# A change to a kernel

A Trainium2 kernel in raw Bass. Each change is traced through the code before it is run; then its result is given, and at the end why.

## The inputs

From the reference program:

~~~python
D_MODEL = 2048
BATCH = 1
SEQ = 128
DEPTH = 1
DEC_BATCH = 1
DEC_SEQ = 512
PAST_LEN = 128
GRID_W = 64
HEAD_DIM = 128
N_DIFF_HEADS = 8
DIFF_QK_DIM = HEAD_DIM // 2
N_GQA_HEADS = 8
N_GQA_KV_HEADS = 2
GQA_GROUP = N_GQA_HEADS // N_GQA_KV_HEADS
MIX_WIDTH = (N_DIFF_HEADS + N_GQA_HEADS) * HEAD_DIM
DIFF_QK_W = N_DIFF_HEADS * 2 * DIFF_QK_DIM
DIFF_V_W = N_DIFF_HEADS * HEAD_DIM
GQA_Q_W = N_GQA_HEADS * HEAD_DIM
GQA_KV_W = N_GQA_KV_HEADS * HEAD_DIM
IN_PROJ_W = 2 * DIFF_QK_W + DIFF_V_W + GQA_Q_W + 2 * GQA_KV_W
N_EXPERTS = 16
CAPACITY_FACTOR = 2
D_EXPERT = D_MODEL // 2
Q_BLOCK = 128
ROPE_THETA = 10000.0
NORM_EPS = 1e-6
N_MOD = 6
kernel_name = "hybrid_diff_gqa_ec_diffusion_step"
~~~

The reference program's inputs, by name, type and shape:

~~~text
x_prompt: float32 [1, 128, 2048]
x_sample: float32 [1, 512, 2048]
c: float32 [1, 2048]
cache_diff_k: float32 [1, 1, 128, 8, 2, 64]
cache_diff_v: float32 [1, 1, 128, 8, 128]
cache_gqa_k: float32 [1, 1, 128, 2, 128]
cache_gqa_v: float32 [1, 1, 128, 2, 128]
c_ctx: float32 [2048]
norm1_g: float32 [1, 2048]
norm2_g: float32 [1, 2048]
w_mod: float32 [1, 2048, 12288]
b_mod: float32 [1, 12288]
w_in: float32 [1, 2048, 4608]
w_out: float32 [1, 2048, 2048]
diff_lambda_q1: float32 [1, 64]
diff_lambda_k1: float32 [1, 64]
diff_lambda_q2: float32 [1, 64]
diff_lambda_k2: float32 [1, 64]
diff_subln_g: float32 [1, 128]
gqa_q_norm_g: float32 [1, 128]
gqa_k_norm_g: float32 [1, 128]
w_router: float32 [1, 2048, 16]
w_expert_gate: float32 [1, 16, 2048, 1024]
w_expert_up: float32 [1, 16, 2048, 1024]
w_expert_down: float32 [1, 16, 1024, 2048]
final_norm_g: float32 [2048]
~~~

## The kernel

This version passes the check below. Parts that the changes do not touch are left out, as marked.

~~~python
import math
from contextlib import ExitStack
import numpy as np
import concourse.bass as bass
from concourse import mybir
from concourse.alu_op_type import AluOpType as ALU
F32 = mybir.dt.float32
F32R = mybir.dt.float32r
BF16 = mybir.dt.bfloat16
U32 = mybir.dt.uint32
ACT = mybir.ActivationFunctionType
AX = mybir.AxisListType.X
P = 128
D = 2048
KC = D // P
LAT, CTX = 512, 128
TOK = LAT + CTX
NT = TOK // P
TL = LAT // P
PAST = 128
NB = 512
HD = 128
DH, GH, KVH = 8, 8, 2
# ... lines 24 to 27 left out
NE = 16
DE = 1024
CL, CX = 2 * LAT // NE, 2 * CTX // NE
CAP = CL + CX
EPS = 1e-6
LAM_INIT = 0.8 - 0.6 * math.exp(-0.3 * 0)
GRID_W = 64
DQ = HD // 2
SLOT = 2048
HALF = 1024
RING_A, RING_B, RING_M, RING_O = 4, 2, 2, 4
# ... lines 39 to 44 left out
ROW_PAD = 16
# ... lines 46 to 84 left out
    at, after = {}, []
# ... lines 86 to 175 left out
XP = [s for s in STEPS if s[0] in ("cvec", "vectors", "bmod", "paired", "cache", "x", "rows", "cols")]
# ... lines 177 to 186 left out
def build(nc, a, rope, outs):
# ... lines 188 to 191 left out
    with ctx:
        def sb(name, shape, dt=F32):
            return ctx.enter_context(nc.sbuf_tensor(name, shape, dt))
# ... lines 195 to 202 stand in the diff
        H0 = 0
        L0 = H0 + KC * TOK
        Q0 = L0 + KC * TOK
        K0 = Q0 + HEADS * TOK
        R0 = K0 + (DH + KVH) * (TOK + PAST)
        W0 = R0 + RING_B * SLOT
        B0 = W0 + HI_B * HALF
        END = B0 + 6016
        M0 = Q0 + DH * TOK
        def rounded_views(stage, runs):
            views, at_word = {}, 0
            with ExitStack() as laid:
                for name, offset, count, words in sorted(runs, key=lambda r: r[1]):
                    if offset > at_word:
                        laid.enter_context(nc.sbuf_tensor(f"{stage}_below_{name}", [P, offset - at_word], F32R))
                    views[name] = [laid.enter_context(nc.sbuf_tensor(f"{stage}_{name}{i}", [P, words], F32R))
                                   for i in range(count)]
                    at_word = offset + count * words
            return views
        OUT_AT = [R0, R0 + SLOT, K0 + HI_D * HALF, K0 + HI_D * HALF + SLOT]
        E_LAST = W0 + 7040
        E_AT = [E_LAST, R0, L0, R0 + SLOT, L0 + SLOT, K0 + HI_D * HALF, L0 + 2 * SLOT, K0 + HI_D * HALF + SLOT,
                L0 + 3 * SLOT, L0 + 4 * SLOT, K0, Q0 + 4 * SLOT]
        assert len(E_AT) == RING_E and E_LAST + SLOT == END and K0 + SLOT <= OUT_AT[2] and OUT_AT[3] + SLOT <= R0
# ... lines 227 to 232 left out
        def at(off, *dims):
            v = arena[:, off:off + int(np.prod(dims))]
            if len(dims) == 2:
                v = v.rearrange("p (a b) -> p a b", a=dims[0])
            elif len(dims) == 3:
                v = v.rearrange("p (a b c) -> p a b c", a=dims[0], b=dims[1])
            elif len(dims) == 4:
                v = v.rearrange("p (a b c d) -> p a b c d", a=dims[0], b=dims[1], c=dims[2])
            return v
# ... lines 242 to 271 left out
        oT = at(L0, HEADS, TOK)
        x1 = at(Q0, NT, D)
        G1 = at(W0, 2, D)
        gtmp = at(W0 + 4096, NB)
        LATE_BUF = [E_LAST, E_LAST + NB, K0 + HI_D * HALF + 2 * SLOT]
        assert LATE_BUF[2] + NB <= R0
        late_acc = at(E_LAST + 2 * NB, 2, NB)
        g2rows = at(LATE_BUF[2], P)[0:2 * KC]
        junkD = at(W0 + 4608, NB // 2).bitcast(BF16)
        wr = at(W0 + 4864, KC, NE)
        wrm = at(W0 + 5120, 2, KC, NE)
        logit = at(W0 + 5632, NT, NE)
        aff = at(W0 + 5712, NT, NE)
        x1T = at(W0 + 5792, 2, 4 * P)
        assert W0 + 5792 + 8 * P <= E_LAST
        oT_hi, oT_lo = [parts_D["oT_hi"][i] for i in HI_AT], parts_D["oT_lo"]
        xs = at(H0, D + ROW_PAD)
        xsP = at(W0 + 4096, D)
        xstage = at(H0 + 2064, KC, CAP)
        xL = at(H0 + 3344, KC, CL)
        xC = at(H0 + 4368, KC, CXP)
        sgL = at(K0 + SLOT, NB)
        sgC = at(K0 + SLOT + NB, NB)
        hidL = at(OUT_AT[3] + SLOT, NB)
# ... lines 296 to 301 stand in the diff
        xrow_out = at(H0 + 8192, D)
        G2 = at(W0 + 2048, D)
        fgB = at(W0, D)
        junkF = at(R0, D)
        finals = [x1[:, t, :] for t in range(TL)] + [at(E_AT[0], D)]
        ident = sb("ident", [P, P])
# ... lines 308 to 312 left out
        pick = sb("pick", [P, 2, 32])
        modT = sb("modT", [P, 6, 2, KC])
        A1 = sb("A1", [P, 2, KC])
# ... lines 316 to 321 stand in the diff
        rstd = sb("rstd", [P, NT])
        ssg = sb("ssg", [P, NT, 4])
        rg = sb("rg", [P, NT, 4])
# ... lines 325 to 333 left out
        rstd2 = sb("rstd2", [P, NT])
        rstdP = sb("rstdP", [P, NT, ROW_PAD])
        cst2 = sb("cst2", [2, 2 * NE])
# ... lines 337 to 346 stand in the diff
        gcol = sb("gcol", [CAP, 1])
        ssf = sb("ssf", [P, NT])
        ssr, rrow = ms2[0:CAP, 0:2], ms2[0:CAP, 2:3]
        rf = sb("rf", [P, NT])
        ps = ctx.enter_context(nc.psum_tensor("ps", [P, 8 * 512], F32))
        def bank(i, n=1):
            return ps[:, 512 * i:512 * (i + n)]
# ... lines 354 to 441 left out
        route_ready = sem("route_ready")
        lexp_done = sem("lexp_done")
        route_turned = sem("route_turned")
        cols_ready = sem("cols_ready")
# ... lines 446 to 452 left out
        gathered = sem("gathered")
        xs_scaled = sem("xs_scaled")
        t1_done = sem("t1_done")
        t1_scaled = sem("t1_scaled")
        xsT_ready = sem("xsT_ready")
# ... lines 458 to 578 left out
        def _(sp):
# ... lines 580 to 583 left out
            def mod_chunk(n):
                where, s, _ = mod_slot(n)
# ... lines 586 to 594 left out
                for i in range(2):
                    src = w_mod_v[2 * j + i, :, 0:2 * D].rearrange("p (m q n) -> q p m n", m=2, q=4)[q]
                    sp.dma_start(quarter_views(n)[:, 2 * i:2 * i + 2, :], src).then_inc(mod_landed[s], 16)
# ... lines 598 to 607 left out
            def chunk_e(e, j):
                s = slot_e(j)
                if j < 16:
                    src = (wg_v, wu_v)[j % 2][bass.ds(e, 1), j // 2].rearrange("e p m -> (e p) m")
                    sp.dma_start(at(s, D), src).then_inc(xlanded[j % RING_E], 16)
                else:
                    src = wd_v[bass.ds(e, 1), j - 16].rearrange("e p n -> (e p) n")
                    sp.dma_start(at(s, D), src).then_inc(xlanded[j % RING_E], 16)
# ... lines 616 to 623 left out
            for cols, src in ((slice(DH * HD, VW), gv_d), (slice(0, NB), dv_d)):
                sp.dma_start(V[:, 0:TL, cols], src[0:LAT, :].rearrange("(t p) c -> p t c", p=P)).then_inc(v_in, 16)
                sp.dma_start(V[:, NT, cols], src[LAT:TOK, :]).then_inc(v_in, 16)
# ... lines 627 to 676 left out
        def _(pe):
# ... lines 678 to 682 left out
            for step in STEPS:
                kind = step[0]
                if kind == "cvec":
                    pe.wait_ge(c_in, 32)
                    b = xp_bank(transposes_before(step))
                    pe.transpose(b[:, 0:32], vrows[:, :], ident[0:32, 0:32]).then_inc(xp_done, 1)
                elif kind == "vectors":
                    pe.wait_ge(small_in, 16 * N_SMALL)
                    b = xp_bank(transposes_before(step))
                    pe.transpose(b[:, 0:33], grows[:, :], ident[0:33, 0:33]).then_inc(xp_done, 1)
                elif kind == "bmod":
                    b = xp_bank(transposes_before(step))
                    pe.transpose(b[:, 0:96], brows[:, :], ident[0:96, 0:96]).then_inc(xp_done, 1)
# ... lines 696 to 700 left out
                elif kind == "cache":
# ... lines 702 to 704 left out
                    for h in range(4 if step[1] < 2 else 2):
                        src = cdk_rows[:, HD * (4 * step[1] + h):HD * (4 * step[1] + h + 1)] if step[1] < 2 \
# ... lines 707 to 709 left out
                elif kind == "cols":
                    pe.wait_ge(mod_copied, step[1] + 1)
                    b = xp_bank(transposes_before(step))
                    for g in range(4):
                        cols = mstage[:, P * g:P * (g + 1)] if step[1] < 4 else by_pairs(mstage)[:, g // 2, g % 2, :]
                        mm = pe.transpose(b[:, P * g:P * (g + 1)], cols, ident[:, :])
                    mm.then_inc(xp_done, 1)
                elif kind == "x":
                    _, t, g = step
# ... lines 719 to 724 left out
                elif kind == "mod":
# ... lines 726 to 733 left out
                    for c in range(4):
# ... lines 735 to 738 left out
                        mm = pe.matmul(bank(5)[32 * c:32 * (c + 1), :], x, w, start=(k == 0), stop=(k == size - 1),
                                       skip_group_check=True)
# ... lines 741 to 752 left out
                elif kind == "projk":
                    _, blk, k = step
                    o = ORDER.index(blk)
                    u = 8 * o + k // 2
                    _, w_hi, w_lo = half_b(u)
# ... lines 758 to 772 left out
                elif kind == "rows":
                    _, blk, t = step
# ... lines 775 to 782 left out
            def four_scored(u):
                _, _, comps, _, _, _ = unit(u)
                qs, ks = slice(P * TL, P * NT), slice(LAT + PAST, LAT + PAST + CTX)
                for i, j in enumerate(four_heads(u)):
                    for c in range(comps):
                        rows = slice(0, HD) if comps == 1 else slice(DQ * c, DQ * (c + 1))
# ... lines 789 to 791 left out
            def scores(u):
                t, j, comps, keys, kh, _ = unit(u)
# ... lines 794 to 799 left out
                k0 = 0
# ... lines 801 to 805 left out
                for n, (c, lo, hi) in enumerate(parts):
                    if n == 3:
                        pe.wait_ge(tail_scored, TAILS[u])
                    rows = slice(0, HD) if comps == 1 else slice(DQ * c, DQ * (c + 1))
# ... lines 810 to 814 left out
            def prob_transposes(u):
                t, j, comps, keys, _, _ = unit(u)
# ... lines 817 to 829 left out
            def values(u):
                t, j, comps, keys, kh, _ = unit(u)
# ... lines 832 to 881 left out
            def raw_transposes(n, t):
# ... lines 883 to 886 left out
                rows = by_pairs(x1[:, t, NB * n:NB * (n + 1)])
# ... lines 888 to 890 left out
            def router(n, t):
                i = NT * n + t
                pe.wait_ge(rt_taken, i + 1)
                for c in range(4):
                    k = 4 * n + c
                    mm = pe.matmul(bank(7)[:, NE * t:NE * (t + 1)], x1T[:, i % 2, P * c:P * (c + 1)],
                                   wrm[:, 0 if t < TL else 1, k, :], start=False, stop=(n == 3 and c == 3),
                                   skip_group_check=True)
                mm.then_inc(logits_done, 1)
            turn = []
            for i in range(32):
                n, h = i // 8, i % 8
                _, w_hi, w_lo = half_d(i)
# ... lines 904 to 908 left out
                for t, j in turns:
# ... lines 910 to 914 left out
                    ts, cs = slice(P * t, P * (t + 1)), slice(NB * j, NB * (j + 1))
# ... lines 916 to 935 left out
                if i == 30:
                    pe.wait_ge(g2_ready, 1)
                    pe.wait_ge(rt_taken, 3 * NT)
                    pe.transpose(bank(6)[0:2 * KC, 0:P], g2T.rearrange("p v k -> p (v k)"), ident[:, :]).then_inc(g2_turned, 1)
# ... lines 940 to 958 left out
                turn.append((3, t))
                router(*turn.pop(0))
            while turn:
# ... lines 962 to 984 stand in the diff
                for q in range(4):
                    mm = pe.matmul(bank(b)[32 * q:32 * q + 32, :], rows[:, 32 * (q % 2):32 * (q % 2) + 32], w_pair[q // 2],
                                   start=start, stop=stop, skip_group_check=True)
                return mm
            def context_round(b, rows, w_four, start, stop):
                for q in range(4):
                    mm = pe.matmul(bank(b)[32 * q:32 * q + 32, :], rows, w_four[q], start=start, stop=stop,
                                   skip_group_check=True)
# ... lines 993 to 1012 left out
                return latent_round(4 + n, hTL[:, f % 4, f // 4, :], (w[n], w[n + 2]), f == 0, f == 7)
            def context_down(f):
                return context_round(6, hTC[:, f % 4, f // 4, :], quarters(f), f == 0, f == 7)
# ... lines 1016 to 1028 stand in the diff
                latent_pair(e, 6)
                latent_pair(e, 7).then_inc(lat_done, 1)
                context_pair(6, 0)
                context_pair(6, 1)
# ... lines 1033 to 1035 left out
                for b in range(4):
                    mm = pe.transpose(bank(3)[:, P * b:P * (b + 1)], hidL[:, P * b:P * (b + 1)], ident[:, :])
# ... lines 1038 to 1047 left out
                for b in range(4):
                    mm = pe.transpose(bank(7)[:, 2 * CXP * b:2 * CXP * (b + 1)], hidC[0:2 * CXP, P * b:P * (b + 1)],
                                      ident[0:2 * CXP, 0:2 * CXP])
# ... lines 1051 to 1065 left out
        def _(act):
# ... lines 1067 to 1071 left out
            def block_out(b):
# ... lines 1073 to 1076 left out
                for t in range(NT):
# ... lines 1078 to 1081 left out
                    if former:
                        act.wait_ge(xp_done, transposes_before(("rows", former[-1], t)) + 1)
# ... lines 1084 to 1094 left out
            for step in STEPS:
                kind = step[0]
                if kind == "lam":
                    act.wait_ge(lam_sum, 1)
                    act.activation(lame[:, :], lams[:, :], ACT.Exp).then_inc(lam_exp, 1)
# ... lines 1100 to 1105 left out
                elif kind == "x" and step[2] % 2 == 0:
                    _, t, g = step
# ... lines 1108 to 1111 left out
                elif kind == "modcopy":
                    mi = step[1]
                    act.wait_ge(mod_done, mi + 1)
                    if mi > 0 and GROUPS[mi - 1] != 2:
                        act.wait_ge(xp_done, transposes_before(("cols", mi - 1)) + 1)
# ... lines 1117 to 1119 left out
                elif kind == "split":
                    u = step[1]
                    raw, w_hi, _ = half_b(u)
# ... lines 1123 to 1137 left out
                elif kind == "rows":
                    _, blk, t = step
# ... lines 1140 to 1157 left out
            def exps(u):
                t, j, comps, keys, _, scale = unit(u)
# ... lines 1160 to 1170 left out
            def take_ot(i, b):
# ... lines 1172 to 1175 left out
                src = b.rearrange("p (h t) -> p h t", h=4)
                if r < 2:
                    act.activation(dst, src, ACT.Copy, scale=sublnT[:, 0:1]).then_inc(ot_taken, 1)
                else:
                    act.activation(dst, src, ACT.Copy).then_inc(ot_taken, 1)
# ... lines 1181 to 1191 left out
            def high_out(i):
                raw, w_hi, _ = half_d(i)
# ... lines 1194 to 1248 left out
            def take_raw(i):
                act.wait_ge(rt_done, i + 1)
                if i >= 2:
                    act.wait_ge(logits_done, i - 1)
                act.activation(x1T[:, i % 2, :], bank(5 + i % 2), ACT.Copy).then_inc(rt_taken, 1)
            def store_rows(n):
                cols = slice(NB * n, NB * (n + 1))
                for dst in (x1_d, acc_d):
                    act.dma_start(dst[:, cols].rearrange("(t p) n -> p t n", p=P), x1[:, :, cols]).then_inc(early_stored, 16)
            for i in range(HI_D, 32 + HI_D - 2):
# ... lines 1259 to 1261 left out
                if n > 0 and 1 <= h <= NT:
                    take_raw(NT * (n - 1) + h - 1)
                if n > 0 and h == 2:
                    squares(n - 1, range(NT))
# ... lines 1266 to 1271 stand in the diff
            act.wait_ge(g2_stored, 16)
            act.dma_start(G2[0:CL, :], mod_d[1, 0].partition_broadcast(CL)).then_inc(g2_in, 16)
# ... lines 1274 to 1291 stand in the diff
                act.wait_ge(x_in[t], 48)
                if t > 0:
                    act.wait_ge(f_squared, t)
                act.activation(junkF, finals[t], ACT.Square, accum_out=ssf[:, t:t + 1]).then_inc(f_squared, 1)
            for e in range(NE):
                if e + 1 < NE:
                    scale_gathered(e + 1, slice(0, D))
                else:
                    act.sem_inc(xs_scaled, 1)
# ... lines 1301 to 1317 left out
                act.activation(xrow_out[0:CL, 0:2 * NB], bank(4, 2)[0:CL, :], ACT.Copy).then_inc(half_taken, 1)
                act.activation(xrow_out[0:CL, 2 * NB:4 * NB], bank(4, 2)[CL:2 * CL, :], ACT.Copy).then_inc(y_taken, 1)
# ... lines 1320 to 1327 left out
        def _(pool):
            def rows16(v):
                return v.rearrange("o (k p) -> (o k) p", p=P)
            pool.memset(ident[:, :], 0.0).then_inc(ident_half, 1)
# ... lines 1332 to 1351 left out
            def mod_chunk(n):
                where, s, _ = mod_slot(n)
                after_mod(pool, n - RING_M if n >= N_MODA + RING_M else N_MODA - 1)
                m, k = GROUPS[group_of(n)], n % KC
                pool.dma_start(at(where, D), w_mod_v[k, :, m * D:(m + 1) * D]).then_inc(mod_landed[s], 16)
# ... lines 1357 to 1365 left out
            for v in range(2):
                pool.dma_start(mod_d[0, v:v + 1, :], b_mod[0:1, 2 * D:3 * D]).then_inc(bias_in, 16)
            dk_v = new_dk.rearrange("b o t h c d -> (b o t) (h c d)")
            for step in STEPS:
# ... lines 1370 to 1372 left out
                elif kind == "modcopy" and GROUPS[step[1]] == 2:
                    pool.wait_ge(bias_in, 32)
                    pool.wait_ge(mod_copied, step[1] + 1)
                    for r in range(4):
                        pool.dma_start(mod_d[0, :, NB * r:NB * (r + 1)],
                                       mstage[32 * r:32 * r + 2, :], accum_op=ALU.add).then_inc(mod_stored, 16)
# ... lines 1379 to 1383 left out
                elif kind == "shape" and step[1] in KEY_BLOCKS and step[2] == TL:
                    b = step[1]
                    if b == 8:
                        pool.wait_ge(roped, ROPED.index((8, TL)) + 1)
                        dst, src = new_gk.rearrange("b o t h d -> (b o t) (h d)"), prow[:, TL, 0:KVH * HD]
                    else:
                        pool.wait_ge(proj_taken, proj_count(b, TL))
                        dst, src = dk_v[:, (b - 2) * NB:(b - 1) * NB], prow[:, TL, :]
                    pool.dma_start(dst, src).then_inc(k_out, 16)
# ... lines 1393 to 1403 left out
            def late_load(j):
# ... lines 1405 to 1408 left out
                pool.dma_start(at(LATE_BUF[j % 3], NB), w_mod_v[k, :, 5 * D + NB * q:5 * D + NB * (q + 1)])\
# ... lines 1410 to 1419 left out
            for t in range(NT):
                cols = slice(NB * 3, D)
                pool.wait_ge(x1_done, NT * 3 + t + 1)
                for dst, stored in ((x1_d, raw_stored), (acc_d, acc_stored)):
                    pool.dma_start(dst[P * t:P * (t + 1), cols], x1[:, t, cols]).then_inc(stored, 16)
# ... lines 1425 to 1427 left out
            for t in range(NT):
                pool.dma_start(rstd_d[P * t:P * (t + 1), :], rstdP[:, t, :]).then_inc(r_stored, 16)
            pool.wait_ge(cols_ready, 1)
            pool.wait_ge(out_done, 4 * NT)
            pool.wait_ge(raw_stored, N_STORED)
# ... lines 1433 to 1441 stand in the diff
            pool.wait_ge(rt_done, 4 * NT)
            pool.wait_ge(x1_squared, 4 * NT)
            for e in AHEAD:
# ... lines 1445 to 1462 stand in the diff
                pool.wait_ge(fms_ready, t + 1)
                power(rf[:, t:t + 1], ssf[:, t:t + 1], 1, frstd_ready)
            pool.wait_ge(fms_ready, NT + 1)
            pool.tensor_tensor(rrow, ssr[:, 0:1], mhalf[0:CAP, 0:1], ALU.pow).then_inc(frstd_ready, 1)
            pool.wait_ge(rows_ready, NE + 2)
            pool.wait_ge(y_out, 16 * NT)
            pool.indirect_dma_start(y_sample[0], bass.IndirectOffsetOnAxis(ap=idxC[0:CL, NE - 1:NE], axis=0),
                                    xrow_out[0:CL, :], None).then_inc(scattered, 16)
            pool.indirect_dma_start(y_prompt[0], bass.IndirectOffsetOnAxis(ap=idxC[0:CX, NE:NE + 1], axis=0),
                                    xrow_out[CL:CAP, :], None).then_inc(scattered, 16)
        @block.vector
        def _(dve):
            steps = [0]
            def link(ins):
                steps[0] += 1
                ins.then_inc(dve_step, 1)
                dve.wait_ge(dve_step, steps[0])
            def bc(v, n, axis=1):
                shape = list(v.shape)
                shape.insert(axis, n)
                return v.unsqueeze(axis).broadcast_to(shape)
# ... lines 1484 to 1488 left out
            def mean_squares(b):
# ... lines 1490 to 1498 left out
                dve.tensor_scalar(ssg[:, :, 0:h], ssg[:, :, 0:h], 1.0 / HD, EPS, ALU.mult, ALU.add).then_inc(rowms_ready, 1)
            def shape_rows(b, t):
# ... lines 1501 to 1506 left out
                if b >= 6:
# ... lines 1508 to 1512 left out
                    if t == TL:
                        dve.tensor_tensor(v3, v3, bc(gains[:, 1 if b == 8 else 0, :], h), ALU.mult).then_inc(roped, 1)
# ... lines 1515 to 1529 left out
                dve.tensor_tensor(v, ry[:, 0:W], rz[:, 0:W], ALU.add).then_inc(roped, 1)
# ... lines 1531 to 1560 left out
            for step in STEPS:
# ... lines 1562 to 1578 left out
                elif kind == "xn":
                    t = step[1]
                    dve.wait_ge(x_squared, t + 1)
                    dve.tensor_scalar(ssx[:, t:t + 1], ssx[:, t:t + 1], 1.0 / D, EPS, ALU.mult, ALU.add).then_inc(ms_ready, 1)
                    dve.wait_ge(rstd_ready, t + 1)
                    dve.tensor_scalar(xrows[:, t, :], xrows[:, t, :], rstd[:, t:t + 1], None, ALU.mult).then_inc(xn_ready, 1)
                elif kind == "x" and step[2] % 2 == 1:
                    _, t, g = step
# ... lines 1587 to 1609 left out
                elif kind == "lam":
                    link(dve.tensor_tensor(lamv[:, 0], lamv[:, 0], lamv[:, 1], ALU.mult))
                    dve.tensor_reduce(lams[:, :], lamv[:, 0], AX, ALU.add).then_inc(lam_sum, 1)
# ... lines 1613 to 1659 left out
            def maxima(u):
                t, j, comps, keys, _, scale = unit(u)
# ... lines 1662 to 1675 left out
            def four_combine(u):
                probs = four_probs(u)
                _, total, inverse, factor = four_stats(u)
# ... lines 1679 to 1688 left out
                dve.tensor_tensor(probs[:, 0:4, :], probs[:, 0:4, :], probs[:, 4:8, :], ALU.add).then_inc(probs_ready, 1)
            def combine(u):
                t, j, comps, keys, _, _ = unit(u)
# ... lines 1692 to 1703 left out
                dve.scalar_tensor_tensor(out=E[:, u % 2, 0, 0:keys], in0=E[:, u % 2, 1, 0:keys], scalar=coef[:, 0:1],
                                         in1=E[:, u % 2, 0, 0:keys], op0=ALU.mult, op1=ALU.add).then_inc(probs_ready, 1)
# ... lines 1706 to 1715 left out
            def head_squares(t, r):
# ... lines 1717 to 1722 left out
                dve.tensor_scalar(sso[:, v, hs], sso[:, v, hs], 1.0 / HD, EPS, ALU.mult, ALU.add).then_inc(oms_ready, 1)
            def head_norms(t, r):
# ... lines 1725 to 1727 left out
                dve.tensor_tensor(od, od, bc(ro[:, t // TL, hs], HD, 2), ALU.mult).then_inc(onorm_ready, 1)
# ... lines 1729 to 1762 left out
            def residual(n):
                for t in range(NT):
# ... lines 1765 to 1769 left out
                    cols = slice(NB * n, NB * (n + 1))
                    if i > 0:
                        dve.wait_ge(x1_done, i)
                    dve.tensor_tensor(gtmp, bank(t), G1[:, v, cols], ALU.mult).then_inc(out_taken, 1)
                    dve.wait_ge(out_taken, i + 1)
                    dve.tensor_tensor(x1[:, t, cols], x1[:, t, cols], gtmp, ALU.add).then_inc(x1_done, 1)
# ... lines 1776 to 1778 left out
            for v in range(2):
                dve.tensor_tensor(wrm[:, v], wr[:, :, :], bc(A2[:, v, :], NE, 2), ALU.mult).then_inc(router_w, 1)
# ... lines 1781 to 1796 left out
            for i in range(32):
# ... lines 1798 to 1805 left out
                if i == 30:
                    dve.wait_ge(late_summed, 4)
                    dve.wait_ge(logits_done, 3 * NT - 1)
                    dve.tensor_tensor(g2T[:, :, :], bank(7)[:, 256:256 + 2 * KC].rearrange("p (v k) -> p v k", v=2),
                                      bc(bmodT[:, 5 * KC:6 * KC], 2), ALU.add).then_inc(g2_ready, 1)
                if i == 3:
                    dve.wait_ge(cst_done, 1)
                    dve.memset(ones[:, :], 1.0)
                    for v in range(2):
                        ins = dve.tensor_scalar(cst2[:, NE * v:NE * (v + 1)], bank(5)[0:2, 0:NE], ident[0:2, v:v + 1], None,
                                                ALU.mult)
                    ins.then_inc(cst_taken, 1)
                if i == 6:
                    dve.wait_ge(cst_done, 2)
                    dve.tensor_copy(cstB[:, :, :], bank(6)[:, 0:2 * NE].rearrange("p (v e) -> p v e", v=2)).then_inc(cst_taken, 1)
# ... lines 1821 to 1826 stand in the diff
            dve.wait_ge(rstd2_ready, 1)
            dve.tensor_copy(rstdP[:, :, :], bc(rstd2[:, :], ROW_PAD, 2)).then_inc(r_spread, 1)
            dve.wait_ge(logits_done, 4 * NT)
            for t in range(NT):
                ins = dve.scalar_tensor_tensor(out=logit[:, t, :], in0=bank(7)[:, NE * t:NE * (t + 1)],
                                               scalar=rstd2[:, t:t + 1], in1=cstB[:, 0 if t < TL else 1, :],
                                               op0=ALU.mult, op1=ALU.add)
            link(ins)
            link(dve.tensor_reduce(lmax[:, :], logit[:, :, :], AX, ALU.max))
            dve.tensor_tensor(logit[:, :, :], logit[:, :, :], bc(lmax[:, :], NE, 2), ALU.subtract).then_inc(route_ready, 1)
# ... lines 1837 to 1880 stand in the diff
                dve.wait_ge(sig_done, e * 2 + 2)
                dve.tensor_tensor(hidC[0:2 * CXP, :], bank(2)[0:2 * CXP, :], sgC[0:2 * CXP, :], ALU.mult).then_inc(hid_ready, 1)
                dve.wait_ge(t1_scaled, e + 2)
                dve.wait_ge(xused, e * XCH + 16)
                shifted(slice(0, KC)).then_inc(xsT_ready, 3)
                dve.tensor_copy(gcol[:, :], gateC[:, bass.ds(e, 1)]).then_inc(gcol_ready, 1)
            def expert_turn(e):
# ... lines 1888 to 1890 left out
                for n in range(2, 4):
                    ins = dve.tensor_copy(xrow_out[CL:CAP, NB * n:NB * (n + 1)], bank(6)[CXP * n:CXP * n + CX, :])
# ... lines 1893 to 1895 left out
                for h, taken, at_least in ((0, half_taken, e + 1), (1, y_taken, e + 2)):
                    cs = slice(2 * NB * h, 2 * NB * (h + 1))
                    dve.wait_ge(taken, at_least)
                    ins = dve.scalar_tensor_tensor(out=xrow_out[0:CAP, cs], in0=xrow_out[0:CAP, cs], scalar=gcol[:, 0:1],
                                                   in1=G2[0:CAP, cs], op0=ALU.mult, op1=ALU.mult)
                ins.then_inc(rows_ready, 1)
# ... lines 1902 to 1916 stand in the diff
            def final_mean(t):
                dve.wait_ge(f_squared, t + 1)
                dve.tensor_scalar(ssf[:, t:t + 1], ssf[:, t:t + 1], 1.0 / D, EPS, ALU.mult, ALU.add).then_inc(fms_ready, 1)
# ... lines 1920 to 1929 left out
            dve.wait_ge(con_out, NE)
            for n in range(2, 4):
                ins = dve.tensor_copy(xrow_out[CL:CAP, NB * n:NB * (n + 1)], bank(6)[CXP * n:CXP * n + CX, :])
# ... lines 1933 to 1939 stand in the diff
                link(dve.scalar_tensor_tensor(out=xrow_out[0:CAP, cs], in0=xrow_out[0:CAP, cs], scalar=gcol[:, 0:1],
                                              in1=G2[0:CAP, cs], op0=ALU.mult, op1=ALU.mult))
                dve.tensor_tensor(xrow_out[0:CAP, cs], xrow_out[0:CAP, cs], xs[0:CAP, cs], ALU.add).then_inc(rows_ready, 1)
# ... lines 1943 to 1946 left out
            link(dve.tensor_tensor(ssr[:, 0:1], ssr[:, 0:1], ssr[:, 1:2], ALU.add))
            dve.tensor_scalar(ssr[:, 0:1], ssr[:, 0:1], 1.0 / D, EPS, ALU.mult, ALU.add).then_inc(fms_ready, 1)
            final_scale(4)
            dve.wait_ge(frstd_ready, NT + 1)
            for h in range(2):
                cs = slice(2 * NB * h, 2 * NB * (h + 1))
                ins = dve.scalar_tensor_tensor(out=xrow_out[0:CAP, cs], in0=xrow_out[0:CAP, cs], scalar=rrow,
                                               in1=fgB[0:CAP, cs], op0=ALU.mult, op1=ALU.mult)
            ins.then_inc(rows_ready, 1)
def rope_tables():
    t = np.arange(LAT)
    row, col = (t // GRID_W).astype(np.float32), (t % GRID_W).astype(np.float32)
    cols = []
    for dim in (DQ, HD):
        sec = dim // 2
        inv = (10000.0 ** (-np.arange(0, sec, 2, dtype=np.float32) / sec)).astype(np.float32)
        ang = np.stack([row[:, None] * inv, col[:, None] * inv], axis=1)
# ... lines 1964 to 1966 left out
    return np.concatenate(cols, axis=1).astype(np.float32)
# ... lines 1968 to 1988 left out
~~~

## The check

Each version is built for the chip and then run in the instruction-level simulator with its race detector on. The run must end, and the outputs must be finite and agree with the reference within bounds. A version can fail by a data race, a semaphore race, a deadlock, NaN or inf, wrong values, a read of memory that it has not written, or a refusal by the build. The simulator fills memory that was never written with NaN and refuses most reads of bytes that still belong to an earlier tile. The race detector takes semaphore waits and drains, with what follows from them, as order. Queue order serves between TensorE's matmuls and transposes, except in the row-tile case below; on another engine it does not order a compute instruction's write after an earlier compute instruction's read, whatever the distance. It also counts as data races, when nothing orders them, two engines on one PSUM bank and 32-partition quadrant, reads included; two matmuls from different row tiles of one tiling mode into one bank and quadrant; and two Pool instructions in which different Q7 cores both read or both write the same 16 partitions, the cores being counted from each operand's start partition. A wait on an engine's compute instruction covers its earlier compute instructions. Most reads of SBUF or PSUM bytes last written under another tensor's name are refused, padding included.

## Change 1, to the kernel above

~~~diff
--- before.py
+++ after.py
@@ -195,8 +195,8 @@
         def sem(name):
             return ctx.enter_context(nc.semaphore(name))
         acc_d = nc.dram_tensor("acc_d", [TOK, D], F32, kind="Internal").ap()
-        x1_d = nc.dram_tensor("x1_d", [TOK, D], F32, kind="Internal").ap()
-        rstd_d = nc.dram_tensor("rstd_d", [TOK, ROW_PAD], F32, kind="Internal").ap()
+        rows_d = nc.dram_tensor("rows_d", [TOK, D + ROW_PAD], F32, kind="Internal").ap()
+        x1_d, rstd_d = rows_d[:, 0:D], rows_d[:, D:D + ROW_PAD]
         gv_d = nc.dram_tensor("gv_d", [TOK, KVH * HD], F32, kind="Internal").ap()
         dv_d = nc.dram_tensor("dv_d", [TOK, NB], F32, kind="Internal").ap()
         mod_d = nc.dram_tensor("mod_d", [2, 2, D], F32, kind="Internal").ap()
@@ -296,6 +296,8 @@
         hidC = at(W0 + 6144, NB)
         assert K0 + SLOT + 2 * NB <= OUT_AT[2] and OUT_AT[3] + SLOT + NB <= R0 and W0 + 6144 + NB <= E_LAST
         AHEAD = range(1, 6)
+        FIRST = [(0, 2, 3), (2, 4, 7), (6, 6, 4), (12, 4, 5)]
+        LATER = [(0, 6, 3), (6, 6, 7), (12, 4, 4)]
         ahead = [x1[:, t, :] for t in range(TL)] + [at(H0 + 4880, D)]
         hTL = at(H0 + 6928, 4, 2, CL)
         hTC = at(H0 + 7440, 4, 2, CXP)
@@ -316,6 +318,7 @@
         A2 = sb("A2", [P, 2, KC])
         lams = sb("lams", [P, 2])
         lame = sb("lame", [P, 2])
+        kind_of = lams[0:2 * NE, :]
         neglam = sb("neglam", [P, 1])
         mhalf = sb("mhalf", [P, 8])
         ssx = sb("ssx", [P, NT])
@@ -337,10 +340,15 @@
         ones = at(W0 + 6816, P)[0:2]
         cstB = sb("cstB", [P, 2, NE])
         lmax = sb("lmax", [P, NT])
-        affT = at(W0, TOK)[0:NE, :]
-        vals = at(W0 + TOK, CAP)[0:NE, :]
-        idx = at(W0 + TOK + CAP, CAP)[0:NE, :].bitcast(U32)
-        idxf = at(W0 + TOK + 2 * CAP, CAP)[0:NE, :]
+        affT = at(W0, LAT)[0:2 * NE, :]
+        vals = at(W0 + LAT, CL)[0:2 * NE, :]
+        idx = at(W0 + LAT + CL, CL)[0:2 * NE, :].bitcast(U32)
+        idxf = at(W0 + LAT + 2 * CL, CL)[0:2 * NE, :]
+        idx_of = at(W0 + LAT + 3 * CL, CAP)[0:2 * NE, :]
+        val_of = at(W0 + LAT + 3 * CL + CAP, CAP)[0:2 * NE, :]
+        fold = at(W0 + LAT + 3 * CL + 2 * CAP, NE)[0:2 * NE, :]
+        aff32 = at(W0 + 1024, TL, 2 * NE)
+        assert LAT + 3 * CL + 2 * CAP + NE <= 1024
         g2T = sb("g2T", [P, 2, KC])
         gateC = sb("gateC", [CAP, NE])
         idxC = sb("idxC", [CAP, NE + 1], U32)
@@ -962,23 +970,27 @@
                 router(*turn.pop(0))
             pe.wait_ge(out_taken, 4 * NT)
             pe.wait_ge(route_ready, 2)
-            for t in range(NT):
-                mm = pe.transpose(bank(1 + t // 4)[0:NE, P * (t % 4):P * (t % 4 + 1)], aff[:, t, :], ident[:, :])
+            for t in range(TL):
+                mm = pe.transpose(bank(1)[0:2 * NE, P * t:P * (t + 1)], aff32[:, t, :], ident[:, :])
             mm.then_inc(route_turned, 1)
             pe.wait_ge(route_ready, 3)
-            pe.transpose(bank(3)[0:CAP, 0:NE], vals[:, :], ident[0:NE, 0:NE])
-            pe.transpose(bank(3)[0:CAP, NE:2 * NE], idxf[:, :], ident[0:NE, 0:NE])
-            pe.transpose(bank(3)[0:CX, 2 * NE:3 * NE], idxf[:, CL:CAP], ident[0:NE, 0:NE]).then_inc(route_turned, 1)
-            pe.wait_ge(cols_ready, 1)
+            for out, sel in ((bank(3)[0:CAP, NE:2 * NE], idx_of), (bank(3)[0:CX, 2 * NE:3 * NE], idx_of[:, CL:CAP])):
+                mm = pe.matmul(out, sel, fold, start=True, stop=True, skip_group_check=True)
+            mm.then_inc(route_turned, 1)
+            pe.wait_ge(route_ready, 4)
+            pe.matmul(bank(3)[0:CAP, 0:NE], val_of, fold, start=True, stop=True, skip_group_check=True).then_inc(route_turned, 1)
+            for _ in range(14):
+                pe.matmul(bank(0)[:, 0:P], ident[:, :], ident[:, :], start=True, stop=True, skip_group_check=True)
+            pe.wait_ge(cols_ready, 2)
             def gathered_transposes(first):
-                for k in range(KC):
-                    if first and k % 6 == 0:
-                        pe.wait_ge(xs_scaled, k // 6 + 1)
-                    mm = pe.transpose(bank((3, 7, 4)[k // 6])[:, CAP * (k % 6):CAP * (k % 6 + 1)],
-                                      xsP[0:CAP, P * k:P * (k + 1)], ident[0:CAP, 0:CAP])
-                    if first and k in (5, 11):
+                for g, (k0, n, b) in enumerate(FIRST if first else LATER):
+                    if first:
+                        pe.wait_ge(xs_scaled, g + 1)
+                    for k in range(k0, k0 + n):
+                        mm = pe.transpose(bank(b)[:, CAP * (k - k0):CAP * (k - k0 + 1)], xsP[0:CAP, P * k:P * (k + 1)],
+                                          ident[0:CAP, 0:CAP])
+                    if first or k == KC - 1:
                         mm.then_inc(t1_done, 1)
-                mm.then_inc(t1_done, 1)
             def landed(e, j):
                 pe.wait_ge(xlanded[j % RING_E], e * (16 * (XCH // RING_E)) + 16 * (j // RING_E + 1))
             def latent_round(b, rows, w_pair, start, stop):
@@ -1016,13 +1028,13 @@
             gathered_transposes(True)
             with pe.Fori(0, NE) as e:
                 for i in range(6):
-                    if i in (0, 3):
-                        pe.wait_ge(xsT_ready, e * 3 + (2 * i // 3 + 1))
+                    if i in (0, 1, 3):
+                        pe.wait_ge(xsT_ready, e * 3 + (0, 1, 1, 2)[i] + 1)
                     latent_pair(e, i)
                     context_pair(i, 0)
                     context_pair(i, 1)
                     if i == 3:
-                        pe.wait_ge(xs_scaled, e + 4)
+                        pe.wait_ge(xs_scaled, e + 5)
                         pe.wait_ge(y_taken, e + 1)
                         pe.wait_ge(con_taken, e + 1)
                         gathered_transposes(False)
@@ -1266,6 +1278,9 @@
                     store_rows(n - 1)
             for t in range(NT):
                 squares(3, (t,))
+                if t >= 2:
+                    take_raw(3 * NT + t - 2)
+            for t in range(NT - 2, NT):
                 take_raw(3 * NT + t)
             act.wait_ge(route_ready, 1)
             act.activation(aff[:, :, :], logit[:, :, :], ACT.Exp).then_inc(lexp_done, 1)
@@ -1274,18 +1289,18 @@
             act.dma_start(G2[CL:CAP, :], mod_d[1, 1].partition_broadcast(CX)).then_inc(g2_in, 16)
             def scale_gathered(n, cols):
                 if n > 0:
-                    act.wait_ge(t1_done, n + 2)
+                    act.wait_ge(t1_done, n + 3)
                 if n in AHEAD:
                     act.wait_ge(rows_ahead, 32 * len(AHEAD))
                     rows, factor = ahead[n - 1], rstdP[0:CAP, n - 1, 0:1]
                 else:
-                    act.wait_ge(gathered, 32 * (n + 1 - (len(AHEAD) if n > 0 else 0)))
+                    act.wait_ge(gathered, 16 * (n + 1 - (len(AHEAD) if n > 0 else 0)))
                     rows, factor = xs, xs[0:CAP, D:D + 1]
                 act.activation(xsP[0:CAP, cols].rearrange("c (i r p) -> c i r p", r=2, p=P), by_pairs(rows[0:CAP, cols]), ACT.Copy,
                                scale=factor).then_inc(xs_scaled, 1)
-            for g in range(3):
-                scale_gathered(0, slice(6 * P * g, min(6 * P * (g + 1), D)))
-            act.wait_ge(cols_ready, 1)
+            for k0, n, _ in FIRST:
+                scale_gathered(0, slice(P * k0, P * (k0 + n)))
+            act.wait_ge(cols_ready, 2)
             act.dma_start(fgB, final_g.partition_broadcast(P)).then_inc(fg_in, 16)
             act.sem_inc(y_taken, 1)
             def final_squares(t):
@@ -1433,9 +1448,8 @@
             pool.wait_ge(early_stored, 96)
             pool.wait_ge(r_stored, 16 * NT)
             def gather(e):
-                for cols, rows in ((slice(0, D), x1_d), (slice(D, D + ROW_PAD), rstd_d)):
-                    pool.indirect_dma_start(xs[0:CAP, cols], None, rows[:, :],
-                                            bass.IndirectOffsetOnAxis(ap=idxC[:, e:e + 1], axis=0)).then_inc(gathered, 16)
+                pool.indirect_dma_start(xs[0:CAP, :], None, rows_d[:, :],
+                                        bass.IndirectOffsetOnAxis(ap=idxC[:, e:e + 1], axis=0)).then_inc(gathered, 16)
             pool.sem_inc(row_free, 1)
             gather(0)
             pool.wait_ge(acc_stored, N_STORED)
@@ -1445,18 +1459,18 @@
                 for dst, rows in ((ahead[e - 1], x1_d), (rstdP[:, e - 1, :], rstd_d)):
                     pool.indirect_dma_start(dst[0:CAP, :], None, rows[:, :],
                                             bass.IndirectOffsetOnAxis(ap=idxC[:, e:e + 1], axis=0)).then_inc(rows_ahead, 16)
-            pool.wait_ge(t1_done, 3)
+            pool.wait_ge(t1_done, 4)
             gather(len(AHEAD) + 1)
             for e in range(NE - 1):
                 if len(AHEAD) + 1 < e + 2 < NE:
-                    pool.wait_ge(t1_done, e + 4)
+                    pool.wait_ge(t1_done, e + 5)
                     gather(e + 2)
                 pool.wait_ge(rows_ready, e + 1)
                 pool.indirect_dma_start(acc_d[:, :], bass.IndirectOffsetOnAxis(ap=idxC[:, e:e + 1], axis=0),
                                         xrow_out[0:CAP, :], None, compute_op=ALU.add).then_inc(scattered, 16)
                 pool.wait_ge(scattered, 16 * (e + 1))
                 pool.sem_inc(row_free, 1)
-            pool.wait_ge(xs_scaled, NE + 2)
+            pool.wait_ge(xs_scaled, NE + 3)
             pool.indirect_dma_start(xs[0:CAP, 0:D], None, acc_d[:, :],
                                     bass.IndirectOffsetOnAxis(ap=idxC[:, NE - 1:NE], axis=0)).then_inc(gathered, 16)
             for t in range(NT):
@@ -1821,6 +1835,9 @@
                 for _ in range(LATE_AT.get(i, 0)):
                     late_piece(late)
                     late += 1
+            link(dve.memset(aff32[:, :, :], -1.0))
+            link(dve.tensor_reduce(kind_of, ident[0:2 * NE, 0:2 * NE].rearrange("p (v e) -> p v e", v=2), AX, ALU.add))
+            link(dve.tensor_tensor(fold, ident[0:2 * NE, 0:NE], ident[0:2 * NE, NE:2 * NE], ALU.add))
             dve.wait_ge(x1_squared, 4 * NT)
             link(dve.tensor_reduce(ms2[:, :], ss2[:, :, :], AX, ALU.add))
             dve.tensor_scalar(ms2[:, :], ms2[:, :], 1.0 / D, EPS, ALU.mult, ALU.add).then_inc(ms2_ready, 1)
@@ -1837,44 +1854,48 @@
             dve.wait_ge(lexp_done, 1)
             link(dve.tensor_reduce(lmax[:, :], aff[:, :, :], AX, ALU.add))
             link(dve.reciprocal(lmax[:, :], lmax[:, :]))
-            dve.tensor_tensor(aff[:, :, :], aff[:, :, :], bc(lmax[:, :], NE, 2), ALU.mult).then_inc(route_ready, 1)
+            for t, kind in ((slice(0, TL), slice(0, NE)), (slice(TL, NT), slice(NE, 2 * NE))):
+                to = aff32[:, :, kind] if kind.start == 0 else aff32[:, TL - 1:TL, kind]
+                ins = dve.tensor_tensor(to, aff[:, t, :], bc(lmax[:, t], NE, 2), ALU.mult)
+            ins.then_inc(route_ready, 1)
             dve.wait_ge(route_turned, 1)
-            link(dve.tensor_copy(affT[:, 0:LAT], bank(1)[0:NE, :]))
-            link(dve.tensor_copy(affT[:, LAT:TOK], bank(2)[0:NE, 0:CTX]))
-            for lo, hi, at0, count in ((0, LAT, 0, CL), (LAT, TOK, CL, CX)):
-                row = affT[:, lo:hi]
-                for r in range(count // 8):
-                    top = slice(at0 + 8 * r, at0 + 8 * r + 8)
-                    link(dve.max(vals[:, top], row))
-                    link(dve.max_index(idx[:, top], vals[:, top], row))
-                    if r < count // 8 - 1:
-                        link(dve.match_replace(row, vals[:, top], row, -1.0))
-            link(dve.tensor_copy(idxf[:, :], idx[:, :]))
-            dve.tensor_scalar(idxf[:, CL:CAP], idxf[:, CL:CAP], float(LAT), None, ALU.add).then_inc(route_ready, 1)
+            row = bank(1)[0:2 * NE, :]
+            for r in range(CL // 8):
+                top = slice(8 * r, 8 * r + 8)
+                link(dve.max(vals[:, top], row))
+                link(dve.max_index(idx[:, top], vals[:, top], row))
+                if r < CL // 8 - 1:
+                    link(dve.match_replace(affT, vals[:, top], row, -1.0))
+                row = affT
+            link(dve.tensor_copy(idxf, idx))
+            dve.tensor_scalar(idx_of[:, 0:CL], idxf, kind_of[:, 0:1], None, ALU.mult)
+            dve.tensor_scalar(idx_of[:, CL:CAP], idxf[:, 0:CX], float(P), kind_of[:, 1:2], ALU.add, ALU.mult).then_inc(route_ready, 1)
+            dve.tensor_scalar(val_of[:, 0:CL], vals, kind_of[:, 0:1], None, ALU.mult)
+            dve.tensor_scalar(val_of[:, CL:CAP], vals[:, 0:CX], kind_of[:, 1:2], None, ALU.mult).then_inc(route_ready, 1)
             dve.wait_ge(route_turned, 2)
-            link(dve.tensor_copy(gateC[:, :], bank(3)[0:CAP, 0:NE]))
-            link(dve.tensor_copy(idxC[:, 0:NE], bank(3)[0:CAP, NE:2 * NE]))
+            dve.tensor_copy(idxC[:, 0:NE], bank(3)[0:CAP, NE:2 * NE])
             dve.tensor_scalar(idxC[0:CX, NE:NE + 1], bank(3)[0:CX, 3 * NE - 1:3 * NE], -float(LAT), None, ALU.add)\
                 .then_inc(cols_ready, 1)
+            dve.wait_ge(route_turned, 3)
+            dve.tensor_copy(gateC[:, :], bank(3)[0:CAP, 0:NE]).then_inc(cols_ready, 1)
+            dve.wait_ge(cols_ready, 2)
             dve.wait_ge(out_done, 4 * NT)
             lat, con = slice(0, CL), slice(CL, CAP)
             kinds = ((0, lat), (1, con))
-            groups = [(g, min(6, KC - 6 * g)) for g in range(3)]
-            def scaled(g):
-                n = groups[g][1]
-                src = bank((3, 7, 4)[g])[:, 0:n * CAP].rearrange("p (k c) -> p k c", k=n)
+            def scaled(k0, n, b):
+                src = bank(b)[:, 0:n * CAP].rearrange("p (k c) -> p k c", k=n)
                 for v, cs in kinds:
-                    ins = dve.tensor_tensor(xstage[:, 6 * g:6 * g + n, cs], src[:, :, cs],
-                                            bc(A2[:, v, 6 * g:6 * g + n], cs.stop - cs.start, 2), ALU.mult)
+                    ins = dve.tensor_tensor(xstage[:, k0:k0 + n, cs], src[:, :, cs],
+                                            bc(A2[:, v, k0:k0 + n], cs.stop - cs.start, 2), ALU.mult)
                 return ins
             def shifted(ks):
                 dve.tensor_tensor(xL[:, ks, :], xstage[:, ks, lat], bc(modT[:, 3, 0, ks], CL, 2), ALU.add)
                 return dve.tensor_tensor(xC[:, ks, 0:CX], xstage[:, ks, con], bc(modT[:, 3, 1, ks], CX, 2), ALU.add)
             def expert_rows(e):
-                dve.wait_ge(t1_done, e + 4)
+                dve.wait_ge(t1_done, e + 5)
                 dve.wait_ge(xsT_ready, e * 3 + 3)
-                for g in range(3):
-                    ins = scaled(g)
+                for group in LATER:
+                    ins = scaled(*group)
                 ins.then_inc(t1_scaled, 1)
                 dve.wait_ge(sig_done, e * 2 + 1)
                 dve.tensor_tensor(hidL, bank(1), sgL, ALU.mult).then_inc(hid_ready, 1)
@@ -1902,15 +1923,17 @@
             dve.sem_inc(con_taken, 1)
             dve.memset(xC[:, :, :], 0.0).then_inc(xC_zero, 1)
             dve.wait_ge(xC_zero, 1)
-            for g in range(3):
+            for g, (k0, n, b) in enumerate(FIRST):
                 dve.wait_ge(t1_done, g + 1)
-                ins = scaled(g)
-                if g == 2:
+                ins = scaled(k0, n, b)
+                if g == len(FIRST) - 1:
                     ins.then_inc(t1_scaled, 1)
                     dve.wait_ge(t1_scaled, 1)
                 else:
                     link(ins)
-                shifted(slice(6 * g, 6 * g + groups[g][1])).then_inc(xsT_ready, 1)
+                ins = shifted(slice(k0, k0 + n))
+                if g != 2:
+                    ins.then_inc(xsT_ready, 1)
             dve.wait_ge(g2_in, 32)
             with dve.Fori(0, NE - 1) as e:
                 expert_turn(e)
@@ -1933,7 +1956,7 @@
             ins.then_inc(con_taken, 1)
             dve.wait_ge(gcol_ready, NE)
             dve.wait_ge(con_taken, NE + 1)
-            dve.wait_ge(gathered, 32 * (NE - len(AHEAD)) + 16)
+            dve.wait_ge(gathered, 16 * (NE - len(AHEAD)) + 16)
             for h, taken, at_least in ((0, half_taken, NE), (1, y_taken, NE + 1)):
                 cs = slice(2 * NB * h, 2 * NB * (h + 1))
                 dve.wait_ge(taken, at_least)
~~~

### Trace

1. The diff, hunk by hunk.
 - DRAM: `x1_d` and `rstd_d` become column slices of one `rows_d` [640, 2064].
 - Constants: `FIRST` and `LATER` give (k0, n, bank) groups over banks 3, 7, 4, 5.
 - `kind_of` is a view of `lams[0:32]`.
 - Routing buffers at W0: `affT`, `vals`, `idx`, `idxf` on 32 partitions, plus new `idx_of`, `val_of`, `fold`, `aff32`.
 - PE: four transposes of `aff32` into bank 1; two matmuls into bank 3 (`route_turned` 2); one more into bank 3 (`route_turned` 3); 14 matmuls into bank 0; wait `cols_ready` 2; grouped gather transposes; new `xsT_ready` and `xs_scaled` thresholds.
 - ACT: `take_raw` interleaved with `squares`; thresholds for `t1_done`, `gathered`, `cols_ready`.
 - Pool: one gather of 2064 columns on 16 counts; `t1_done` and `xs_scaled` thresholds.
 - DVE: three set-up instructions, joint top-k, the selected and masked rows, `idxC` before `gateC`, grouped scaling, the last `gathered` wait.

2. W0 layout. Do the new buffers fit and not collide? CL=64, CX=16, CAP=80. `affT` 0..512, `vals` to 576, `idx` to 640, `idxf` to 704, `idx_of` to 784, `val_of` to 864, `fold` to 880, `aff32` 1024..1152. All lie in G1 (W0..W0+4096). G1 is read by `dve.tensor_tensor(gtmp, bank(t), G1[...])`, followed by `dve.wait_ge(out_taken, i + 1)`. The place of `residual(3)` is left out, but the following `x1_squared` 4*NT wait on the same engine needs its results, and the memset and the two other set-up instructions sit directly before that wait. The space closes.

3. Set-up values. Reducing `ident[0:32, 0:32]` as (v e) gives `kind_of` = (1,0) on partitions 0..15 and (0,1) on 16..31. `fold` is 1 at (p, p mod 16). Each is linked. `lams` was last needed by the early Exp.

4. `aff32`. First trip: `aff32[:, :, 0:16]` from `aff[:, 0:4]`. Last trip: `aff32[:, 3:4, 16:32]` from `aff[:, 4:5]`. Everything else holds -1. After four transposes into `bank(1)[0:32, ...]`, context values sit in rows 16..31 at columns 384..511. The old bank 1 reads close by `pe.wait_ge(out_taken, 4 * NT)`. Transpose reads wait for `route_ready` 2, which is the increment on the second write and covers the first.

5. Top-k. r=0 reads bank 1 with one PSUM input, and `match_replace` writes all of `affT` [32, 512]; r=1 to 7 read `affT`. Does a context row reach the -1 filler? It has 128 positive values and only 64 are taken. Context index: 384+c, plus 128 is 512+c, the row number in `rows_d`; this matches the old `LAT` addition. Latent rows take 64 as before.

6. Fold matmul: out[c, e] = idx_of[e, c] + idx_of[16+e, c]. For c<64 only row e is nonzero; for c≥64 only row 16+e. The slice `idx_of[:, CL:CAP]` lands on partitions 0..15 at columns 32..47. All three matmuls use K=32 from partition 0, one row tile, so PE order serves among them. Each has start and stop; clearing bits in bank 3 leaves the earlier data. The values are right.

7. Order on bank 3. DVE issues in this order: `idx_of` (`route_ready` 3), `val_of` (`route_ready` 4), `dve.wait_ge(route_turned, 2)`, `dve.tensor_copy(idxC[:, 0:NE], bank(3)[0:CAP, NE:2 * NE])`, then the `tensor_scalar` reading `bank(3)[0:CX, 47:48]` (`cols_ready` 1), then the wait for `route_turned` 3. PE issues the index matmuls (`route_turned` 2), `pe.wait_ge(route_ready, 4)`, then `pe.matmul(bank(3)[0:CAP, 0:NE], val_of, fold, ...)` (`route_turned` 3).
 Is the `idxC` read ordered against the `val_of` matmul? The matmul needs only `route_ready` 4, which DVE raises before its reads of bank 3. The reads need only `route_turned` 2, raised before the matmul. DVE does not wait for 3 until both reads have been issued, and PE has no `cols_ready` wait until after the matmul. No chain runs either way.
 The columns differ (0..15 against 16..31 and 47), but the bank is 3 and the partitions 0..79 share quadrants 0 to 2. The Trainium skill's PSUM page states that a TensorE write and a VectorE read on one bank and quadrant at once collide even at disjoint columns. The check counts it as a data race. In the old code all three transposes preceded `route_turned` 2, so this pair is new.

8. Does the early gather use finished indices? Pool waits `cols_ready` 1, on the second `idxC` write, which covers the first. Closed. `fgB` over W0..W0+2048 waits for `cols_ready` 2, which follows `route_turned` 3 and so the last `val_of` and `fold` reads. Closed.

9. Bank 0 matmuls: 14 writes of 128 columns, old readers covered by `out_taken`, no later read of those values in printed lines.

10. Counts. `xs_scaled`: four for e=0, then one per trip; PE waits e+5, so 5 at e=0 is `scale_gathered(1)`. `t1_done`: 4 up front; ACT for n=1 waits 4, DVE e=0 waits 5, Pool waits 4 then e+5. `xsT_ready`: groups 0, 1, 3 increment; i=0 waits 1 (k 0..1), i=1 waits 2 (k 2..5), i=3 waits 3 (the rest); later trips add 3 at once. `gathered`: n=0 waits 16; n=6 waits 16*(7-5)=32, the second gather; the last wait is 16*11+16=192, with 11 gathers (e=0 and 6..15) and the final one. All agree. Groups hold at most 6*80=480 columns, within a bank.

11. ACT reorder: `squares(3, (t,))` for t=2 is followed by `take_raw(15)`, and so on to `take_raw(19)`; each index occurs once and in order. The squares depend on `x1_done` from DVE, so no printed cycle appears.

12. Sliced `x1_d` and `rstd_d` as indirect sources carry row step 2064, and the second starts at column 2048. How the builder scales the index is not shown; the verdict does not rest on it.

13. Weighing. Arithmetic, counts and lifetimes hold. The fault is step 7: the `val_of` matmul writes bank 3 while DVE may be reading bank 3, and no semaphore orders them on any schedule. It is met in the routing phase, before any expert work. The race detector should report a data race on PSUM bank 3.

Verdict before the run: it fails with a data race (chance of passing: 6 in 100).

### Result

The version was refused by the build.

~~~text
AssertionError: indirect_dma_start: the indexed AP [[2064, 640], [1, 2048]] (in_ when in_offset is given, out when out_offset is given) must be contiguous. The chip reads each indexed row at base + index * (product of the sizes after the offset axis) and ignores the AP's strides. Index a contiguous view instead, for example flatten the tensor and multiply the indices by the real row stride.
  line 2009, in kernel: build(nc, args, rope, outs)
  line 1342, in build: @block.gpsimd
  line 1460, in _: pool.indirect_dma_start(dst[0:CAP, :], None, rows[:, :],
~~~

## Trying a fix

The build stops at the `AHEAD` gather. Its indexed source is [[2064, 640], [1, 2048]], which is `x1_d` after change 1 made it the slice `rows_d[:, 0:D]`. An indexed row is addressed with the product of the sizes after the offset axis, here 2048, while the real row step is 2064. The `rstd_d` slice has the same slip: 16 against 2064, with a start at column 2048. `gather` itself reads whole rows of `rows_d` and is sound. The repair needs contiguous sources without widening the 2048-word `ahead` slots. `acc_d` receives the same x1 rows and is complete by then; a contiguous `rstd_d` needs its own stores. Step 7's bank 3 pair, hidden by the refusal, is mended too: `val_of` is folded into bank 2.

~~~diff
--- before.py
+++ after.py
@@ -197,5 +197,6 @@
         acc_d = nc.dram_tensor("acc_d", [TOK, D], F32, kind="Internal").ap()
         rows_d = nc.dram_tensor("rows_d", [TOK, D + ROW_PAD], F32, kind="Internal").ap()
-        x1_d, rstd_d = rows_d[:, 0:D], rows_d[:, D:D + ROW_PAD]
+        x1_d, rstd_cols = rows_d[:, 0:D], rows_d[:, D:D + ROW_PAD]
+        rstd_d = nc.dram_tensor("rstd_d", [TOK, ROW_PAD], F32, kind="Internal").ap()
         gv_d = nc.dram_tensor("gv_d", [TOK, KVH * HD], F32, kind="Internal").ap()
         dv_d = nc.dram_tensor("dv_d", [TOK, NB], F32, kind="Internal").ap()
@@ -979,5 +980,5 @@
             mm.then_inc(route_turned, 1)
             pe.wait_ge(route_ready, 4)
-            pe.matmul(bank(3)[0:CAP, 0:NE], val_of, fold, start=True, stop=True, skip_group_check=True).then_inc(route_turned, 1)
+            pe.matmul(bank(2)[0:CAP, 0:NE], val_of, fold, start=True, stop=True, skip_group_check=True).then_inc(route_turned, 1)
             for _ in range(14):
                 pe.matmul(bank(0)[:, 0:P], ident[:, :], ident[:, :], start=True, stop=True, skip_group_check=True)
@@ -1442,10 +1443,11 @@
             pool.wait_ge(r_spread, 1)
             for t in range(NT):
-                pool.dma_start(rstd_d[P * t:P * (t + 1), :], rstdP[:, t, :]).then_inc(r_stored, 16)
+                for dst in (rstd_cols, rstd_d):
+                    pool.dma_start(dst[P * t:P * (t + 1), :], rstdP[:, t, :]).then_inc(r_stored, 16)
             pool.wait_ge(cols_ready, 1)
             pool.wait_ge(out_done, 4 * NT)
             pool.wait_ge(raw_stored, N_STORED)
             pool.wait_ge(early_stored, 96)
-            pool.wait_ge(r_stored, 16 * NT)
+            pool.wait_ge(r_stored, 32 * NT)
             def gather(e):
                 pool.indirect_dma_start(xs[0:CAP, :], None, rows_d[:, :],
@@ -1457,5 +1459,5 @@
             pool.wait_ge(x1_squared, 4 * NT)
             for e in AHEAD:
-                for dst, rows in ((ahead[e - 1], x1_d), (rstdP[:, e - 1, :], rstd_d)):
+                for dst, rows in ((ahead[e - 1], acc_d), (rstdP[:, e - 1, :], rstd_d)):
                     pool.indirect_dma_start(dst[0:CAP, :], None, rows[:, :],
                                             bass.IndirectOffsetOnAxis(ap=idxC[:, e:e + 1], axis=0)).then_inc(rows_ahead, 16)
@@ -1878,5 +1880,5 @@
                 .then_inc(cols_ready, 1)
             dve.wait_ge(route_turned, 3)
-            dve.tensor_copy(gateC[:, :], bank(3)[0:CAP, 0:NE]).then_inc(cols_ready, 1)
+            dve.tensor_copy(gateC[:, :], bank(2)[0:CAP, 0:NE]).then_inc(cols_ready, 1)
             dve.wait_ge(cols_ready, 2)
             dve.wait_ge(out_done, 4 * NT)
~~~

Every indexed source is now contiguous. `early_stored` and `acc_stored` cover the `acc_d` rows, and the first scatter follows `rows_ahead` through ACT's wait, `xs_scaled` 5 and `rows_ready` 1. The `r_stored` total becomes 160, so a left-out wait on that semaphore would be a risk. Bank 2's old reads close by `out_taken`, and `cols_ready` 2 orders its new read before the expert writes. Races elsewhere in the large change remain the main doubt. Chance of passing: 77 in 100.

The patched version passed the check.

The pass confirms that the contiguous sources cure the refusal; it was not run on a chip. The single 16-count gather stays for expert 0 and for experts 6 to 15; the `AHEAD` loop still makes two gathers for each of experts 1 to 5, as in change 1. The patch adds five more stores of `rstdP`, and a second copy of those rows in DRAM. The move to bank 2 answers step 7's pair, but no run tested that hunk alone, so it is not proven needed. The `r_stored` total assumed no left-out wait on that semaphore. That `acc_d` is complete at the `AHEAD` gathers also rests on `N_STORED`, whose value is left out.

## Why change 1 failed

The builder accepts only a contiguous indexed pattern, because a row's address is taken from the sizes after the offset axis and the strides are ignored. The rule comes from the message. Before the change `x1_d` and `rstd_d` were two whole tensors, so row step and row size agreed in the early gather and in the AHEAD loop alike. The new `gather` indexes all of `rows_d`, where they still agree.

On a chip. The build refuses this version, so no program exists and nothing reaches a chip.

The trace in hindsight. Step 12 went wrong. It noted "indirect sources carry row step 2064" and then set the point aside with "the verdict does not rest on it". It left open how the builder scales the index, yet still treated the verdict as independent of it. The printed code showed that the change turned contiguous indexed tensors into strided slices, while the AHEAD loop still indexed them. A build refusal comes before any race, so this operand had to be ranked first.

Step 7's reasoning stands in the code: the `val_of` matmul wrote bank 3, quadrants 0 to 2, unordered with the `idxC` reads. The patched version does not have that pair, since the matmul and the `gateC` read both use `bank(2)`. No run shows that race. Step 13 named step 7 as the fault and forecast a report from the race detector; that was false for this run, which the build refused before the simulator started. Step 10's counts (32 for n=6, 192 at the end) agree with one 16-count transfer per gather, and the patched version passed with them.

To carry over. When a change replaces a whole DRAM tensor by a view of another, such as a column slice, find every indirect DMA that indexes it, as source or as destination, and see that the indexed view is contiguous. For a column slice, compare its row step with the product of its sizes after the offset axis; unequal values are refused by the build.
